# A change to a kernel

A Trainium2 kernel in Tile. Each change is traced through the code before it is run; then its result is given, and at the end why.

## The inputs

From the reference program:

~~~python
D_MODEL = 1024
BATCH = 1
SEQ = 256
DEPTH = 2
CTX_LEN = 256
GRID_W = 64
EPS = 1e-6
ROPE_BASE = 10000.0
Q_BLOCK = 128
MLA_HEADS = 8
MLA_Q_RANK = 384
MLA_KV_RANK = 256
MLA_NOPE = 64
MLA_ROPE = 32
MLA_V = 64
MLA_SCALE = (MLA_NOPE + MLA_ROPE) ** -0.5
GLA_HEADS = 4
GLA_DK = 64
GLA_DV = 128
GLA_GATE_RANK = 16
GLA_GATE_TAU = 16.0
GLA_CHUNK = 64
GLA_QK_W = GLA_HEADS * GLA_DK
GLA_V_W = GLA_HEADS * GLA_DV
NA_HEADS = 8
NA_HEAD_DIM = 64
NA_KH = 8
NA_KW = 16
NA_W = NA_HEADS * NA_HEAD_DIM
NA_SCALE = NA_HEAD_DIM ** -0.5
FFN_HIDDEN = ((8 * D_MODEL + 3 * 256 - 1) // (3 * 256)) * 256
N_BRANCH = 3
MLA_OUT_W = MLA_HEADS * MLA_V
A_SPLITS = (MLA_Q_RANK, MLA_KV_RANK, MLA_ROPE)
B_SPLITS = (GLA_QK_W, GLA_QK_W, GLA_V_W, GLA_V_W, GLA_GATE_RANK, GLA_GATE_RANK)
C_SPLITS = (NA_W, NA_W, NA_W)
GROUP_SPLITS = (sum(A_SPLITS), sum(B_SPLITS), sum(C_SPLITS), N_BRANCH * D_MODEL)
IN_WIDTH = sum(GROUP_SPLITS)
kernel_name = "hybrid_mla_gla_natten_adaln_trunk"
~~~

The reference program's inputs, by name, type and shape:

~~~text
x: float32 [1, 256, 1024]
c: float32 [1, 1024]
ctx: float32 [1, 256, 1024]
c_ctx: float32 [1024]
w_mod: float32 [2, 1024, 6144]
b_mod: float32 [2, 6144]
norm1_w: float32 [2, 1024]
w_in: float32 [2, 1024, 6848]
mla_q_norm_w: float32 [2, 384]
mla_kv_norm_w: float32 [2, 256]
mla_w_q_up: float32 [2, 384, 768]
mla_w_kv_up: float32 [2, 256, 1024]
gla_w_gate_f: float32 [2, 16, 256]
gla_b_gate_f: float32 [2, 256]
gla_w_gate_b: float32 [2, 16, 256]
gla_b_gate_b: float32 [2, 256]
gla_norm_w: float32 [2, 128]
na_rpb: float32 [2, 8, 15, 31]
w_a_o: float32 [2, 512, 1024]
w_b_o: float32 [2, 512, 1024]
w_c_o: float32 [2, 512, 1024]
w_out: float32 [2, 1024, 1024]
norm2_w: float32 [2, 1024]
w_ffn_in: float32 [2, 1024, 5632]
w_ffn_out: float32 [2, 2816, 1024]
final_norm_w: float32 [1024]
~~~

## The kernel

This version passes the check below. Parts that the changes do not touch are left out, as marked.

~~~python
from contextlib import ExitStack
import numpy as np
import concourse.bass as bass
import concourse.tile as tile
from concourse import mybir
from concourse._compat import with_exitstack
F32 = mybir.dt.float32
F32R = mybir.dt.float32r
I32 = mybir.dt.int32
U32 = mybir.dt.uint32
AF = mybir.ActivationFunctionType
ALU = mybir.AluOpType
AX = mybir.AxisListType
L = 2
D = 1024
KD = 8
NT = 512
EPS = 1e-6
MLA_SCALE = 96.0 ** -0.5
HID = 22
CAPS = {"s": 70, "raw": 3, "hi": 3, "lo": 3, "wm": 2, "sm": 24, "b": 8}
# ... lines 22 to 28 stand in the diff
def layer_units(l):
    u = []
    z = 0
    for i in range(3):
        u.append(("in", [(k, z + 128 * i, 128) for k in range(8)]))
    for i in range(2):
        u.append(("in", [(k, 384 + 128 * i, 128) for k in range(8)]))
    u.append(("misc", None))
    for n in range(EARLY):
        u.append(("in", [(k, 3776 + 128 * n, 128) for k in range(8)]))
    qt = []
    for a in range(2):
        qt += [("n", 4 * a), ("n", 4 * a + 2), ("r", 4 * a)]
    for i in range(3):
        u.append(("qup", qt[2 * i : 2 * i + 2]))
    u.append(("kup", None))
    u.append(("vup", None))
    for c0 in (2752, 2240):
        for i in range(4):
            u.append(("in", [(k, c0 + 128 * i, 128) for k in range(8)]))
    for g in range(2):
        for half in range(2):
            u.append(("in", [(4 * half + k, 3264 + 256 * g, 256) for k in range(4)]))
    for br, mat in ((0, "a"), (2, "c"), (1, "b")):
        if br == 2:
            for i in range(2):
                u.append(("in", [(k, 672 + 128 * i, 128) for k in range(8)]))
            for i in range(2):
                u.append(("in", [(k, 928 + 128 * i, 128) for k in range(8)]))
            for c0 in (1184, 1696):
                for g in range(2):
                    for half in range(2):
                        u.append(("in", [(4 * half + k, c0 + 256 * g, 256) for k in range(4)]))
        for n in range(0, 8, 2):
            if br or n >= EARLY:
                u.append(("in", [(k, 3776 + 1024 * br + 128 * n, 128) for k in range(8)]))
            u.append((mat, [(k, 128 * (n + j), 128) for j in range(2) for k in range(4)]))
            if br or n >= EARLY:
                u.append(("in", [(k, 3776 + 1024 * br + 128 * (n + 1), 128) for k in range(8)]))
    for n in range(8):
        u.append(("out", [(k, 128 * n, 128) for k in range(8)]))
    for gi, (j0, j1) in enumerate(GROUPS):
        for j in range(j0, j1):
            u.append(("f1", [(k, 128 * j, 128) for k in range(8)]))
            u.append(("f1", [(k, 2816 + 128 * j, 128) for k in range(8)]))
# ... lines 74 to 85 left out
class _View:
# ... lines 87 to 89 left out
    def shape(self):
        return [self.p1 - self.p0] + list(self.cols.shape)
# ... lines 92 to 146 left out
TABLE = {AF.Exp: 0, AF.Tanh: 0, AF.Ln: 5, AF.Silu: 18}
SEM = {("pe", "pe"): 0.0, ("act", "act"): 130.0, ("dve", "dve"): 125.0, ("act", "dve"): 140.0, ("dve", "act"): 140.0,
       ("pe", "act"): 210.0, ("pe", "dve"): 210.0, ("act", "pe"): 230.0, ("dve", "pe"): 230.0}
class _Plan:
# ... lines 151 to 154 left out
    def tile(self, tag, shape, dtype, name, space="sbuf"):
# ... lines 156 to 161 left out
    def record(self, eng, name, args, kw):
# ... lines 163 to 166 left out
        if "out" in kw:
            w.append(kw["out"])
            rest = list(args)
        else:
            w.append(args[0])
            rest = list(args[1:])
# ... lines 173 to 213 left out
        if eng == "pe":
            self.last_pe = op.idx
            rows = w[0].p1 - w[0].p0
            if name == "matmul" and r[0].dtype == F32 and rows <= 64:
                if self.lead and w[0].p0 not in self.lead:
                    op.cost = 56.0 if rows > 32 else 27.0
                    self.lead.add(w[0].p0)
# ... lines 221 to 227 left out
    def price(eng, name, w, r, kw):
# ... lines 229 to 242 left out
        if eng == "act":
            c = (50 if psum else 95) + 0.833 * n
            for k in ("bias", "scale"):
# ... lines 246 to 254 left out
    def schedule(self):
# ... lines 256 to 338 left out
        while done < n:
# ... lines 340 to 386 left out
            for x in list(wake):
# ... lines 388 to 444 left out
def tile_trunk(ctx: ExitStack, tc: tile.TileContext, xin, wst, wm0, wmt, cbc_in, ct_in, cols_in, fin_in,
# ... lines 446 to 449 left out
    def slab(name, dt=F32, shape=None):
        return nc.tile("s", shape or [128, 512], dt, name)
    def wtile(tag, name, dt=F32, shape=None):
        return nc.tile(tag, shape or [128, 1024], dt, name)
    def small(name):
        return nc.tile("sm", [128, 8], F32, name)
    def bank(name, shape=None):
        return nc.tile("b", shape or [128, 512], F32, name, "psum")
    if True:
# ... lines 459 to 479 left out
        def take(n_units=1):
            r = []
            for i in range(state["pos"], state["pos"] + n_units):
                idx, n = seq[i]
                raw = wtile("raw", f"raw{i}")
                nc.sync.dma_start(raw[:, :n], wst[idx, :, :n])
                hi = wtile("hi", f"hi{i}", F32R)
                lo = wtile("lo", f"lo{i}", F32R)
                split_to(hi[:, :n], lo[:, :n], raw[:, :n])
                r.append((hi, lo))
            state["pos"] += n_units
            return r if n_units > 1 else r[0]
# ... lines 492 to 500 left out
        for k in range(KD):
# ... lines 502 to 513 left out
        zero, one = zc[:, 0:1], zc[:, 1:2]
        warm = slab("warm")
        nc.vector.memset(warm, 0.0)
        wps = bank("warm", [128, 512])
        for _ in range(3):
            nc.tensor.matmul(wps, warm[:, 0:128], warm, start=True, stop=True)
        nc.scalar.activation(zc[:, 2:3], zero, AF.Silu, bias=zero)
# ... lines 521 to 523 left out
        def mod_finish(l, chunk, vs=(0, 1)):
            s = slice(8 * chunk, 8 * chunk + 8)
            for v in vs:
                nc.vector.tensor_tensor(out=md[l][:, v, s], in0=md[l][:, v, s], in1=cols[l][:, 21 + 8 * chunk : 29 + 8 * chunk], op=ALU.add)
                if chunk in (1, 4):
                    w = 0 if chunk == 1 else 1
                    nc.vector.scalar_tensor_tensor(out=Acol[l][:, v, 8 * w : 8 * w + 8], in0=md[l][:, v, s], scalar=1.0,
                                                   in1=cols[l][:, 8 * w : 8 * w + 8], op0=ALU.add, op1=ALU.mult)
# ... lines 532 to 534 left out
        def mod_jobs(l, chunks, vs):
            jobs = []
            tiles = {}
            def load(m):
                t = wtile("wm", f"wm{l}_{m}")
# ... lines 540 to 557 left out
        def drive(mains, filler=None, ftotal=1.0, mods=()):
            total = float(sum(c for c, _ in mains))
            done, fdone = 0.0, 0.0
            mods = list(mods)
            nm, mi = len(mods), 0
            for _, g in mains:
                for c in g():
                    done += c
                    while filler is not None and fdone < ftotal * done / total:
                        f = next(filler, None)
                        if f is None:
                            filler = None
                        else:
                            fdone += f
                    nc.pinned = True
                    while mi < nm and mi < nm * done / total:
                        mods[mi]()
                        mi += 1
                    nc.pinned = False
            if filler is not None:
                for _ in filler:
                    pass
            while mi < nm:
                mods[mi]()
                mi += 1
        def gemm(ps, lhs, rhs, ks, width):
            n = len(ks)
            c = 0
            for i, k in enumerate(ks):
                lh, ll = lhs(k)
                rh, rl = rhs(k)
                nc.tensor.matmul(ps, lh, rh, start=(i == 0), stop=False)
                nc.tensor.matmul(ps, lh, rl, start=False, stop=False)
                nc.tensor.matmul(ps, ll, rh, start=False, stop=(i == n - 1))
                c += 3 * max(107, width * 0.42)
                if i % 2 == 1 and i < n - 1:
                    yield c
                    c = 0
            yield c
        def split_to(hi, lo, src):
            nc.scalar.copy(hi, src)
            nc.vector.tensor_tensor(out=lo, in0=src, in1=hi.bitcast(F32), op=ALU.subtract)
        def rsqrt(src, scale, n, name):
            v = small(name + "v")[:, :n]
            a = small(name + "a")[:, :n]
            b = small(name + "b")[:, :n]
            y = small(name + "y")[:, :n]
            nc.vector.tensor_scalar(out=v, in0=src, scalar1=scale, scalar2=EPS, op0=ALU.mult, op1=ALU.add)
            nc.vector.tensor_scalar(out=y.bitcast(I32), in0=v.bitcast(I32), scalar1=-0.5, scalar2=float(0x5F3759DF), op0=ALU.mult, op1=ALU.add)
            for _ in range(3):
                nc.vector.tensor_tensor(out=a, in0=y, in1=y, op=ALU.mult)
                nc.vector.scalar_tensor_tensor(out=b, in0=a, scalar=-0.5, in1=v, op0=ALU.mult, op1=ALU.mult)
                nc.vector.scalar_tensor_tensor(out=y, in0=b, scalar=1.5, in1=y, op0=ALU.add, op1=ALU.mult)
            return y
        def rstd(accs, n, scale, name):
            ps = bank(name + "p", [128, 512])
# ... lines 614 to 617 left out
        def spread(y, n, name):
# ... lines 619 to 621 left out
            bc = bank(name + "b", [128, 512])
            nc.tensor.matmul(bc[:, :n], ones, dg[:, :n], start=True, stop=True)
            return bc
        def rstd_bc(accs, n, scale, name, res):
            y = rstd(accs, n, scale, name)
            yield 900
            res.append(spread(y, n, name))
            yield 900
        def square_acc(accs, src, i, n, name, apart=True):
            t = slab(name)[:, : src.shape[-1]]
            nc.scalar.activation(t, src, AF.Square, bias=zero)
            if 0 < i < n - 1 or (i == n - 1 and not apart):
                nc.vector.tensor_tensor(out=accs[0], in0=accs[0], in1=t, op=ALU.add)
            else:
                accs.append(t)
        def norm_mod(l, which, v, c0, n, acc, hs, uh, ul, name, res=None):
            res = [] if res is None else res
            yield from rstd_bc(acc, n, 1.0 / D, name, res)
            bc = res[0]
            sh0 = 0 if which == 0 else 24
            for k in range(KD):
                t = slab(f"{name}t{k}")[:, :n]
                hi, lo, sh = uh[k][:, c0 : c0 + n], ul[k][:, c0 : c0 + n], md[l][:, v, sh0 + k : sh0 + k + 1]
                nc.vector.scalar_tensor_tensor(out=t, in0=hs[k][:, c0 : c0 + n], scalar=Acol[l][:, v, 8 * which + k : 8 * which + k + 1],
                                               in1=bc[:, :n], op0=ALU.mult, op1=ALU.mult)
                nc.scalar.activation(hi, t, AF.Identity, bias=sh)
                nc.vector.scalar_tensor_tensor(out=lo, in0=t, scalar=sh, in1=hi.bitcast(F32), op0=ALU.add, op1=ALU.subtract)
            yield 100
        def softmax_items(lat_only, S_fn, V, heads, bias_fn, fin_fn, name):
            items = [(hp, s, q, e) for hp in range(heads // 2) for s in range(1 if lat_only else 2) for q in range(2) for e in range(2)]
            P, PT, PO = {}, {}, {}
            def st_S(it):
# ... lines 654 to 657 left out
                ps = bank(f"{name}s{hh}_{s}_{q}", [128, 512])
# ... lines 659 to 661 left out
                m = small("m")
                nc.vector.tensor_reduce(out=m[:, 1:2], in_=ps[:, :nk], op=ALU.max, axis=AX.X, negate=True)
                p = slab(f"{name}p{hh}_{s}_{q}")
                nc.scalar.activation(p[:, :nk], ps[:, :nk], AF.Exp, bias=m[:, 1:2], accum_out=m[:, 2:3])
# ... lines 666 to 669 left out
            def st_T(it):
# ... lines 671 to 675 left out
                ps = bank(f"{name}t{hp}_{s}_{q}_{e}", [128, 4, 128])
                for k in range(n):
                    nc.tensor.transpose(ps[:, k], p[:, 128 * k : 128 * k + 128], ident)
                for a in range(n // 2):
                    nc.scalar.copy(PT[hp, s, e][a][:, :, 128 * q : 128 * q + 128], ps[:, 2 * a : 2 * a + 2])
                return 107 * n
            def st_O(hp, s):
                n = 4 if s == 0 else 2
                if s == 0:
                    PO[hp] = bank(f"{name}o{hp}")
                pt = [PT.pop((hp, s, e)) for e in range(2)]
                for k in range(n):
                    for e in range(2):
                        c = 128 * hp + 64 * e
                        nc.tensor.matmul(PO[hp][64 * e : 64 * e + 64, 256 * s : 256 * s + 256], V[2 * s + k][:, c : c + 64], pt[e][k // 2][:, k % 2],
                                         start=(k == 0), stop=(k == n - 1))
                if s == 1 or lat_only:
                    w = 256 if lat_only else 512
                    fin_fn(hp, PO.pop(hp)[:, :w], w)
                return 429 * n
            n = len(items)
            pend = []
            for i in range(n + 4):
                if i < n:
                    yield st_S(items[i])
                if 2 <= i < n + 2:
                    it = items[i - 2]
                    yield st_T(it)
                    if it[2] == 1 and it[3] == 1:
                        pend.append((i + 1, it[0], it[1]))
                if pend and pend[0][0] <= i:
                    _, hp, s = pend.pop(0)
                    yield st_O(hp, s)
            for _, hp, s in pend:
                yield st_O(hp, s)
        NF = 5
        fw, fr = {}, {}
        wrow = {}
        def x_mod(k, v):
            c = slice(256 * v, 256 * v + 256)
            nc.scalar.activation(xt[k][:, c], xt[k][:, c], AF.Identity, scale=Acol[0][:, v, k : k + 1], bias=md[0][:, v, k : k + 1])
        def load_rows(k):
            for half in range(2):
                i = 2 * k + half
                if k >= KD - VMODS:
                    wrow[k, half] = wtile(VTAGS[i - 2 * (KD - VMODS)], f"wm0_{i}")
                    nc.sync.dma_start(wrow[k, half], wmt[0, 8 * (1 - half) + k])
                elif i < 9:
                    t = wtile(("raw", "hi", "lo")[i % 3], f"wmr{i}", shape=[128, 4, 256])
                    nc.sync.dma_start(t, wm0[k, half])
                    wrow[k, half] = [t[:, j] for j in range(4)]
                else:
                    t = [slab(f"wmr{i}{e}", shape=[128, 2, 256]) for e in "ab"]
                    for e in range(2):
                        nc.sync.dma_start(t[e], wm0[k, half, :, 2 * e : 2 * e + 2])
                    wrow[k, half] = [t[j // 2][:, j % 2] for j in range(4)]
        def load_first(half):
            for i in range(NF):
                t = slab(f"fr{i}")
                nc.sync.dma_start(t, wst[i, :, 512 * half : 512 * half + 512])
                fr[i, half] = t
        def split_first(half):
            for i in range(NF):
                hi, lo = slab(f"fh{i}", F32R), slab(f"fl{i}", F32R)
                split_to(hi, lo, fr.pop((i, half)))
                fw[i, half] = (hi, lo)
        def row_mods(k):
            c = cols[0]
            if k >= KD - VMODS:
                for half in range(2):
                    m = 8 * (1 - half) + k
                    for v in range(2):
                        nc.vector.scalar_tensor_tensor(out=junk, in0=wrow[k, half], scalar=1.0, in1=cbc[:, v], op0=ALU.mult, op1=ALU.mult,
                                                       accum_out=md[0][:, v, m : m + 1])
                    nc.vector.tensor_scalar(out=md[0][:, :, m], in0=md[0][:, :, m], scalar1=c[:, 21 + m : 22 + m], scalar2=None, op0=ALU.add)
                nc.vector.tensor_scalar(out=Acol[0][:, :, k], in0=md[0][:, :, 8 + k], scalar1=1.0, scalar2=c[:, k : k + 1], op0=ALU.add, op1=ALU.mult)
                return
            ps = bank(f"mr{k}", [128, 512])
            for half in range(2):
                for j in range(4):
                    nc.tensor.matmul(ps[32 * j : 32 * j + 32, 0:256], ctp[:, 4 * half + j], wrow[k, half][j], start=(half == 0), stop=(half == 1))
            row = slab(f"mrow{k}")
            nc.scalar.copy(row[:, 0:256], ps[:, 0:256])
            pt = bank(f"mt{k}", [128, 2, 2])
            for i in range(2):
                nc.tensor.matmul(pt[:, i], row[:, 128 * i : 128 * i + 128], sel, start=True, stop=True)
            nc.vector.tensor_scalar(out=md[0][:, :, 8 + k], in0=pt[:, 0], scalar1=c[:, 29 + k : 30 + k], scalar2=None, op0=ALU.add)
            nc.vector.tensor_scalar(out=Acol[0][:, :, k], in0=md[0][:, :, 8 + k], scalar1=1.0, scalar2=c[:, k : k + 1], op0=ALU.add, op1=ALU.mult)
            nc.vector.tensor_scalar(out=md[0][:, :, k], in0=pt[:, 1], scalar1=c[:, 21 + k : 22 + k], scalar2=None, op0=ALU.add)
        uh = [slab(f"uh0_{k}", F32R) for k in range(KD)]
        ul = [slab(f"ul0_{k}", F32R) for k in range(KD)]
        xt = [None] * KD
# ... lines 768 to 772 left out
        nc.scalar.activation(cbc[:, 0], cbc[:, 0], AF.Silu, bias=zero)
        nc.scalar.activation(cbc[:, 1], cbc[:, 1], AF.Silu, bias=zero)
# ... lines 775 to 780 left out
        for k in range(KD):
            square_acc(accs, h[k], k, KD, f"sq0_{k}")
# ... lines 783 to 793 left out
        nc.scalar.activation(ctp[:, :, 0:2], ct, AF.Silu, bias=zero)
        sel = small("sel")[:, 0:2]
        nc.vector.tensor_tensor(out=sel, in0=ident[:, 0:2], in1=ident[:, 32:34], op=ALU.add)
        for i in (64, 96):
            nc.vector.tensor_tensor(out=sel, in0=sel, in1=ident[:, i : i + 2], op=ALU.add)
# ... lines 799 to 803 left out
        zps = [bank(f"zf{i}") for i in range(NF)]
        for k in range(KD):
# ... lines 806 to 808 left out
            if k + 1 < KD:
# ... lines 810 to 819 left out
            if k + 1 < KD:
                x_scaled(k + 1)
            split_to(uh[k], ul[k], xt[k])
            ws = [[x[:, 128 * (k % 4) : 128 * (k % 4) + 128] for x in fw[i, k // 4]] for i in range(NF)]
            for i in range(NF):
                nc.tensor.matmul(zps[i], ws[i][0], uh[k], start=(k == 0), stop=False)
                nc.tensor.matmul(zps[i], ws[i][1], uh[k], start=False, stop=False)
            for i in range(NF):
                nc.tensor.matmul(zps[i], ws[i][0], ul[k], start=False, stop=(k == KD - 1))
# ... lines 829 to 834 left out
        for l in range(L):
            last = l == L - 1
            NQ = 256 if last else 512
# ... lines 838 to 841 left out
            nc.scalar.copy(gw[0:98], gwr[0:98])
            nc.vector.tensor_scalar(out=gwr[64:98], in0=gwr[64:98], scalar1=const[64:98, 2048:2049], scalar2=None, op0=ALU.mult)
            nc.vector.scalar_tensor_tensor(out=gw[64:98], in0=gw[64:98].bitcast(F32), scalar=const[64:98, 2049:2050], in1=gwr[64:98],
                                           op0=ALU.mult, op1=ALU.add)
# ... lines 846 to 848 left out
            def fm(n, evac, nk=8, hi=uh, lo=ul, cols_n=128):
                def g():
                    w = take()
                    ps = bank("z")
                    yield from gemm(ps[:cols_n, :n], lambda k: (w[0][:, cols_n * k : cols_n * (k + 1)], w[1][:, cols_n * k : cols_n * (k + 1)]),
                                    lambda k: (hi[k][:, :n], lo[k][:, :n]), range(nk), n)
                    evac(ps)
                return (nk * 3 * max(107, n * 0.42), g)
            def tm(ntok, evac):
                def g():
                    w = take(2)
                    for t in range(ntok):
                        ps = bank("zt")
                        yield from gemm(ps[:, :256], lambda k: (uh[k][:, 128 * t : 128 * t + 128], ul[k][:, 128 * t : 128 * t + 128]),
                                        lambda k: (w[k // 4][0][:, 256 * (k % 4) : 256 * (k % 4) + 256], w[k // 4][1][:, 256 * (k % 4) : 256 * (k % 4) + 256]),
                                        range(8), 256)
                        evac(t, ps)
# ... lines 866 to 868 left out
            def ev_qd(i):
                def e(ps):
                    square_acc(accq, ps[:, :NQ], i, 3, f"sqq{i}", False)
                    t = slab(f"qf{i}")
                    nc.scalar.activation(t[:, :NQ], ps[:, :NQ], AF.Identity, bias=zero, scale=cl[:, 16 + i : 17 + i])
                    qf.append(t)
                return e
            def ev_kd(i):
                def e(ps):
                    square_acc(acck, ps, i, 2, f"sqk{i}", False)
                    t = slab(f"kf{i}")
                    nc.scalar.activation(t, ps, AF.Identity, bias=zero, scale=cl[:, 19 + i : 20 + i])
# ... lines 881 to 884 left out
            def rope(x, r, n):
# ... lines 886 to 889 left out
                nc.vector.tensor_tensor(out=x[r, :256], in0=x[r, :256], in1=sw[r, :256], op=ALU.add)
            def ev_misc(ps):
                nc.scalar.copy(lra[0:32], ps[0:32])
                nc.vector.tensor_tensor(out=lra[32:64], in0=ps[0:32], in1=lra[0:32].bitcast(F32), op=ALU.subtract)
                nc.scalar.copy(lra[64:96], lra[0:32].bitcast(F32))
                nc.scalar.activation(lra[96:98], const[96:98, 1024:1536], AF.Identity, bias=one[96:98], scale=0.0)
# ... lines 896 to 898 left out
                nc.scalar.copy(kr[0:32], x[0:32])
                nc.scalar.copy(kr[32:64], kr[0:32].bitcast(F32))
# ... lines 901 to 903 left out
            def ev_nk(ps):
                a, b, lo = slab("nka", F32R), slab("nkb", F32R), slab("nkl", F32R)
                for t, r, z in ((a, up, dn), (b, dn, up)):
                    nc.scalar.copy(t[r], ps[r])
                    nc.vector.tensor_tensor(out=lo[r], in0=ps[r], in1=t[r].bitcast(F32), op=ALU.subtract)
                    nc.scalar.copy(t[z], t[r].bitcast(F32))
# ... lines 910 to 922 left out
            else:
                drive([fm(NQ, ev_qd(i)) for i in range(3)] + [fm(512, ev_kd(i)) for i in range(2)],
                      filler=fills, ftotal=8000.0)
            qn = [(slab(f"qnh{i}", F32R), slab(f"qnl{i}", F32R)) for i in range(3)]
            kn = [(slab(f"knh{i}", F32R), slab(f"knl{i}", F32R)) for i in range(2)]
            def norms():
                r = []
                yield from rstd_bc(accq, NQ, 1.0 / 384, "nq", r)
                for i in range(3):
                    nc.vector.tensor_tensor(out=qf[i][:, :NQ], in0=qf[i][:, :NQ], in1=r[0][:, :NQ], op=ALU.mult)
                    split_to(qn[i][0][:, :NQ], qn[i][1][:, :NQ], qf[i][:, :NQ])
                yield 500
                r = []
                yield from rstd_bc(acck, 512, 1.0 / 256, "nk", r)
                for i in range(2):
                    nc.vector.tensor_tensor(out=kf[i], in0=kf[i], in1=r[0], op=ALU.mult)
                    split_to(kn[i][0], kn[i][1], kf[i])
                yield 500
            gates = {}
            def ev_gate(key):
                def e(ps):
                    t = slab("gt")
                    nc.scalar.activation(t[:, :NQ], ps[:, :NQ], AF.Tanh, bias=zero, scale=0.5)
                    gates[key] = t
                return e
            drive([fm(512, ev_misc, cols_n=64)] + [fm(NQ, ev_gate((0, n))) for n in range(EARLY)], filler=norms(), ftotal=6500.0)
            q2, qr, k2, kl = {}, {}, {}, {}
            vm = []
            def per_head(d, hh, name):
                if last and hh % 2:
# ... lines 953 to 957 left out
            def qup():
# ... lines 959 to 962 left out
                for i, (kind, h0) in enumerate(tiles):
                    if i % 2 == 0:
                        w = take()
                    o = 384 * (i % 2)
                    ps = bank("qu")
                    yield from gemm(ps[:, :NQ], lambda k: (w[0][:, o + 128 * k : o + 128 * k + 128], w[1][:, o + 128 * k : o + 128 * k + 128]),
# ... lines 969 to 975 left out
                    else:
# ... lines 977 to 979 left out
                        split_to(xh[:, :NQ], xl[:, :NQ], x[:, :NQ])
                        for j in range(4):
# ... lines 982 to 985 left out
                            nc.scalar.copy(t(slice(64, 96)), xh[b, :NQ].bitcast(F32))
            def kup():
                w = take()
                for i in range(4):
                    ps = bank("ku")
                    yield from gemm(ps, lambda k: (w[0][:, 256 * i + 128 * k : 256 * i + 128 * k + 128], w[1][:, 256 * i + 128 * k : 256 * i + 128 * k + 128]),
                                    lambda k: kn[k], range(2), 512)
                    kl[i] = slab("kl", F32R)
                    for j, (r, z) in enumerate(((up, dn), (dn, up))):
                        t = k2[2 * i + j] = slab("k2", F32R)
                        nc.scalar.copy(t[r], ps[r])
                        nc.vector.tensor_tensor(out=kl[i][r], in0=ps[r], in1=t[r].bitcast(F32), op=ALU.subtract)
                        nc.scalar.copy(t[z], t[r].bitcast(F32))
            def vup():
                w = take()
                for t in range(4):
                    ps = bank("vu")
                    yield from gemm(ps, lambda k: (kn[k][0][:, 128 * t : 128 * t + 128], kn[k][1][:, 128 * t : 128 * t + 128]),
                                    lambda k: (w[0][:, 512 * k : 512 * k + 512], w[1][:, 512 * k : 512 * k + 512]), range(2), 512)
                    v = slab(f"vm{t}")
                    nc.scalar.copy(v, ps)
                    vm.append(v)
            drive([(11700, qup), (5200, kup), (5200, vup)])
# ... lines 1009 to 1019 left out
            def ev_v(dst, g):
                def e(t, ps):
                    if dst[t] is None:
                        dst[t] = slab("tv")
                    nc.scalar.copy(dst[t][:, 256 * g : 256 * g + 256], ps[:, :256])
                return e
            def ev_g(g):
                def e(t, ps):
# ... lines 1028 to 1031 left out
                    nc.scalar.activation(th[:, :256], ps[:, :256], AF.Tanh, bias=zero, scale=0.5)
                    nc.vector.scalar_tensor_tensor(out=d, in0=th[:, :256], scalar=1.0, in1=ps[:, :256], op0=ALU.add, op1=ALU.mult)
# ... lines 1034 to 1037 left out
            def ev_dup(dst, i, n, scale):
                def e(ps):
                    for j in range(2):
                        t = slab("gqk")
                        src = ps[64 * j : 64 * j + 64, :n]
                        if scale == 1.0:
                            nc.scalar.copy(t[0:64, :n], src)
# ... lines 1045 to 1050 left out
            def gla_decays():
                las, sp = [], []
                for t in range(4):
                    ps = bank("gz", [128, 512])
# ... lines 1055 to 1057 left out
                    nc.scalar.activation(a, ps, AF.Abs, bias=zero)
                    nc.vector.tensor_scalar(out=la, in0=ps, scalar1=0.0, scalar2=None, op0=ALU.min)
                    nc.scalar.activation(a, a, AF.Exp, bias=zero, scale=-1.0)
                    las.append(la)
                    sp.append(a)
                    yield 860
                for la, a in zip(las, sp):
                    nc.scalar.activation(a, a, AF.Ln, bias=one)
                    nc.vector.tensor_tensor(out=la, in0=la, in1=a, op=ALU.subtract)
                yield las
            dec = const_tile([128, 4, 8], F32, "dec", f"dec{l}")
            def gla_prep(las):
                for hh in range(4):
                    ps = bank("gc", [128, 512])
# ... lines 1072 to 1076 left out
                    nc.scalar.activation(ec, ps, AF.Exp, bias=zero)
                    nc.scalar.activation(ei, ps, AF.Exp, bias=zero, scale=-1.0)
# ... lines 1079 to 1083 left out
                    yield 1800
            def fin_A(i, ps, w):
                yA[0][i], yA[1][i] = slab("yah", F32R), slab("yal", F32R)
                split_to(yA[0][i][:, :w], yA[1][i][:, :w], ps)
            def fill1():
                yield from softmax_items(last, mla_S, vm, 8, None, fin_A, "ma")
            mains = [fm(512, ev_nk) for _ in range(4)] + [fm(NQ, ev_nq) for _ in range(4)] + [tm(4, ev_v(nv, g)) for g in range(2)]
            if l == 0:
                mods = mod_jobs(0, (2, 3, 4, 5), (0, 1))
            else:
                mods = mod_jobs(1, (2, 3, 4, 5), (0,))
            drive(mains, filler=fill1(), ftotal=52000.0 if not last else 34000.0, mods=mods[:12])
            macc = [None] * 8
            mh, ml = [None] * 8, [None] * 8
            def merge(bi, y):
                def pair():
                    early = cnt[0] < EARLY and bi == 0
                    if not early:
                        yield from fm(NQ, ev_gate((bi, cnt[0])))[1]()
                    wpj = take()
                    for j in range(2):
                        n = cnt[0]
                        cnt[0] += 1
                        if j == 1 and not early:
                            yield from fm(NQ, ev_gate((bi, n)))[1]()
                        ps = bank("proj")
                        o = 512 * j
                        yield from gemm(ps[:, :NQ], lambda k: (wpj[0][:, o + 128 * k : o + 128 * k + 128], wpj[1][:, o + 128 * k : o + 128 * k + 128]),
                                        lambda k: (y[0][k][:, :NQ], y[1][k][:, :NQ]), range(4), NQ)
                        gt = gates.pop((bi, n))
                        if bi == 0:
                            macc[n] = slab("macc")
                            nc.vector.scalar_tensor_tensor(out=macc[n][:, :NQ], in0=gt[:, :NQ], scalar=1.0, in1=ps[:, :NQ], op0=ALU.add, op1=ALU.mult)
                        else:
                            nc.vector.scalar_tensor_tensor(out=gt[:, :NQ], in0=gt[:, :NQ], scalar=1.0, in1=ps[:, :NQ], op0=ALU.add, op1=ALU.mult)
                            nc.vector.tensor_tensor(out=macc[n][:, :NQ], in0=macc[n][:, :NQ], in1=gt[:, :NQ], op=ALU.add)
                        if bi == 2:
                            mh[n], ml[n] = slab("mh", F32R), slab("ml", F32R)
                            split_to(mh[n][:, :NQ], ml[n][:, :NQ], macc[n][:, :NQ])
# ... lines 1123 to 1135 left out
            def na_bias(ps, hh, q):
# ... lines 1137 to 1140 left out
                nc.vector.tensor_tensor(out=ps[:, :256], in0=ps[:, :256], in1=nbias[hh][:, q], op=ALU.add)
            def fin_C(i, ps, w):
                yCf[i] = slab("ycf")
                nc.scalar.copy(yCf[i][:, :w], ps)
            def fill2():
                yield from softmax_items(last, na_S, nv, 8, na_bias, fin_C, "na")
            mains = merge(0, yA)
            mains += [fm(NQ, ev_dup(qq, i, NQ, 0.125)) for i in range(2)] + [fm(512, ev_dup(kk, i, 512, 1.0)) for i in range(2)]
            drive(mains, filler=fill2(), ftotal=52000.0 if not last else 34000.0, mods=mods[12:20])
            yB = ([None] * 4, [None] * 4)
            def gla():
                las = None
                for r in gla_decays():
                    if isinstance(r, list):
                        las = r
                    else:
                        yield r
                yield from gla_prep(las)
# ... lines 1159 to 1166 left out
                ctx_out = not last
                def kv(t):
                    ps = bank("gkt", [128, 4, 128])
# ... lines 1170 to 1172 left out
                    nc.scalar.copy(kt, ps)
                    yield 430
                    for half in range(2):
                        r = slice(64 * half, 64 * half + 64)
                        c = 2 * t + half
                        pk = bank("gkv", [128, 4, 128])
# ... lines 1179 to 1184 left out
                        yield 860
                def att(t):
                    w = slice(128 * t, 128 * t + 128)
                    a = slab("gatt")
                    for d in range(2):
                        r = slice(64 * d, 64 * d + 64)
                        ps = bank("gat", [128, 4, 128])
# ... lines 1192 to 1194 left out
                        yield 860
                    nc.vector.tensor_tensor(out=a, in0=bufs[0], in1=bufs[1], op=ALU.add)
# ... lines 1197 to 1199 left out
                def scan(cs_f, cs_b, Sp, first):
# ... lines 1201 to 1204 left out
                    for cf, cb in zip(cs_f, cs_b):
                        for d, c in ((0, cf), (1, cb)):
# ... lines 1207 to 1209 left out
                            else:
# ... lines 1211 to 1213 left out
                                else:
                                    for hh in range(4):
                                        nc.vector.scalar_tensor_tensor(out=Sp[c][r, hh], in0=src[r, hh], scalar=dec[r, hh, cp_ : cp_ + 1],
                                                                       in1=kvs[cp_][r, hh], op0=ALU.mult, op1=ALU.add)
                            st[d] = (Sp[c], c)
                    return (st[0], st[1])
                def o_tile(t):
                    po = bank("go", [128, 4, 128])
                    for hh in range(4):
                        nc.tensor.matmul(po[:, hh], atts[t][:, 128 * hh : 128 * hh + 128], gv[t][:, 128 * hh : 128 * hh + 128], start=True, stop=False)
                        for half in range(2):
                            c = 2 * t + half
                            nc.tensor.matmul(po[64 * half : 64 * half + 64, hh], qq[hh][:, 64 * c : 64 * c + 64], Sp[c][:, hh], start=False, stop=True)
                    ss = small("gss")
                    jk = slab("gjk")
                    for hh in range(4):
                        nc.scalar.activation(jk[:, 128 * hh : 128 * hh + 128], po[:, hh], AF.Square, bias=zero, accum_out=ss[:, hh : hh + 1])
# ... lines 1231 to 1238 left out
                for cf in ([4, 5, 6, 7], [0, 1, 2, 3]):
                    tt = (cf[0] // 2, cf[0] // 2 + 1)
                    for t in tt:
                        yield from kv(t)
                        if t in ts:
                            yield from att(t)
                    st = scan(cf, cf[::-1], Sp, st)
                    for t in tt:
                        if t in ts:
                            o_tile(t)
                            yield 2600
# ... lines 1250 to 1252 left out
                for hh in range(4):
                    ps = bank("gyT", [128, 4, 128])
# ... lines 1255 to 1257 left out
                    split_to(yB[0][hh][:, :NQ], yB[1][hh][:, :NQ], ps.rearrange("p a b -> p (a b)")[:, :NQ])
                    yield 430
            nc.vector.tensor_scalar(out=gn, in0=gn, scalar1=0.5, scalar2=None, op0=ALU.mult)
            def split_C():
                for i in range(4):
                    yC[0][i], yC[1][i] = slab("ych", F32R), slab("ycl", F32R)
                    split_to(yC[0][i][:, :NQ], yC[1][i][:, :NQ], yCf[i][:, :NQ])
                    yCf[i] = None
                yield 1
            mains = [tm(4, ev_v(gv, g)) for g in range(2)] + [tm(nq, ev_g(g)) for g in range(2)]
            drive(mains + [(1, split_C)] + merge(1, yC), filler=gla(), ftotal=42000.0 if not last else 28000.0, mods=mods[20:26])
            drive(merge(2, yB), mods=mods[26:])
            if not last:
                h = []
                for k in range(KD):
                    t = slab(f"h{k}")
                    nc.sync.dma_start(t, xin[k])
                    h.append(t)
            acc2 = ([], [])
            uh = [slab(f"uf{k}", F32R) for k in range(KD)]
            ul = [slab(f"ug{k}", F32R) for k in range(KD)]
            def resid(n, ps, c0, w, col, acc, nm):
                nc.vector.scalar_tensor_tensor(out=h[n][:, c0 : c0 + w], in0=ps, scalar=col, in1=h[n][:, c0 : c0 + w], op0=ALU.mult, op1=ALU.add)
                if acc is not None:
                    square_acc(acc, h[n][:, c0 : c0 + w], n, KD, nm, last or c0 > 0)
            def wout(v, acc):
                c0 = 256 * v
                def mk(n):
                    def g():
                        w = take()
                        ps = bank("wo")
                        yield from gemm(ps[:, :256], lambda k: (w[0][:, 128 * k : 128 * k + 128], w[1][:, 128 * k : 128 * k + 128]),
                                        lambda k: (mh[k][:, c0 : c0 + 256], ml[k][:, c0 : c0 + 256]), range(8), 256)
                        resid(n, ps[:, :256], c0, 256, gh[l][:, v, n : n + 1], acc, "n2sq")
                        if last:
                            raw_mod(n)
                    return g
                return [(2600, mk(n)) for n in range(8)]
            if last:
                rh = [slab(f"rh{k}", F32R) for k in range(KD)]
                rl = [slab(f"rl{k}", F32R) for k in range(KD)]
            def raw_mod(k):
                a, sh = Acol[l][:, 0, 8 + k : 9 + k], md[l][:, 0, 24 + k : 26 + k]
                nc.scalar.activation(rh[k][:, 256:258], sh, AF.Identity, bias=zero)
                nc.vector.tensor_tensor(out=rl[k][:, 256:258], in0=sh, in1=rh[k][:, 256:258].bitcast(F32), op=ALU.subtract)
                nc.scalar.activation(rh[k][:, :256], h[k][:, :256], AF.Identity, bias=zero, scale=a)
                nc.vector.scalar_tensor_tensor(out=rl[k][:, :256], in0=h[k][:, :256], scalar=a, in1=rh[k][:, :256].bitcast(F32),
                                               op0=ALU.mult, op1=ALU.subtract)
            drive(wout(0, acc2[0]))
            if not last:
                drive(wout(1, acc2[1]), filler=norm_mod(l, 1, 0, 0, 256, acc2[0], h, uh, ul, f"n2l{l}"), ftotal=4000.0)
                pend = norm_mod(l, 1, 1, 256, 256, acc2[1], h, uh, ul, f"n2c{l}")
            else:
                rbc = []
                for _ in norm_mod(l, 1, 0, 0, 256, acc2[0], h, uh, ul, f"n2l{l}", rbc):
                    pass
                pend = None
                rn = slab("rn")
# ... lines 1316 to 1351 stand in the diff
                    wt = take()
                    ps = bank("fo")
                    yield from gemm(ps[:, c0 : c0 + w], lambda j: (wt[0][:, 128 * (j - j0) : 128 * (j - j0) + 128], wt[1][:, 128 * (j - j0) : 128 * (j - j0) + 128]),
                                    lambda j: (hid[j][0][:, c0 : c0 + w], hid[j][1][:, c0 : c0 + w]), range(j0, j1), w)
                    for v in range(2):
                        a, b = max(c0, 256 * v), min(c0 + w, 256 * v + 256)
                        if b > a:
# ... lines 1359 to 1366 stand in the diff
            drive([ffn_in_tile(j) for j in range(8, 15)], mods=mods[6:12])
            drive([ffn_out_tile(1, n, 0, NQ, None) for n in range(8)])
            for j in range(8, 15):
                del hid[j]
            drive([ffn_in_tile(j) for j in range(15, 22)], mods=mods[12:])
            acc1 = ([], [])
            drive([ffn_out_tile(2, n, 0, 256, acc1[0]) for n in range(8)])
            if not last:
                uh2 = [slab(f"uh1_{k}", F32R) for k in range(KD)]
                ul2 = [slab(f"ul1_{k}", F32R) for k in range(KD)]
                drive([ffn_out_tile(2, n, 256, 256, acc1[1]) for n in range(8)],
                      filler=norm_mod(l + 1, 0, 0, 0, 256, acc1[0], h, uh2, ul2, "n1l"), ftotal=4000.0)
                pre = norm_mod(l + 1, 0, 1, 256, 256, acc1[1], h, uh2, ul2, "n1c")
                uh, ul = uh2, ul2
        fdiag = []
        for i in range(2):
            t = slab(f"fdiag{i}")
            for k in range(4):
                nc.vector.tensor_scalar(out=t[:, 128 * k : 128 * k + 128], in0=ident, scalar1=fin[:, 4 * i + k : 4 * i + k + 1], scalar2=None, op0=ALU.mult)
            fdiag.append(t)
        po = [[bank(f"fin{j}_{i}") for i in range(2)] for j in range(2)]
        y = rstd(acc1[0], 256, 1.0 / D, "nf")
        for k in range(KD):
            c = slice(128 * (k % 4), 128 * (k % 4) + 128)
            for j in range(2):
                nc.tensor.matmul(po[j][k // 4][:, c], h[k][:, 128 * j : 128 * j + 128], fdiag[k // 4][:, c], start=True, stop=True)
        for j in range(2):
            for i in range(2):
                t = slab(f"o{j}_{i}")
                if i == 0:
                    nc.scalar.activation(t, po[j][i], AF.Copy, scale=y[:, j : j + 1])
                else:
                    nc.vector.tensor_scalar(out=t, in0=po[j][i], scalar1=y[:, j : j + 1], scalar2=None, op0=ALU.mult)
                nc.sync.dma_start(out[128 * j : 128 * j + 128, 512 * i : 512 * i + 512], t)
    sb = ctx.enter_context(tc.tile_pool(name="sb", bufs=1))
    ps = ctx.enter_context(tc.tile_pool(name="ps", bufs=1, space=bass.MemoryType.PSUM))
    nc.emit(tc.nc, tc, sb, ps)
def _constants(np):
    p = np.arange(128)
    c = np.zeros((128, 2050), np.float32)
    c[:, 0:128] = np.eye(128)
    c[:, 128:256] = 1.0
# ... lines 1409 to 1424 left out
def _layout(np, inp):
# ... lines 1426 to 1458 left out
    wm = f["w_mod"]
    a["wm0"] = wm[0][:, :2048].reshape(2, 4, 128, 2, 8, 128)[:, :, :, ::-1].transpose(4, 0, 2, 1, 3, 5).reshape(8, 2, 128, 4, 256)
    a["wmt"] = wm.transpose(0, 2, 1).reshape(L, 48, 128, 1024)
# ... lines 1462 to 1488 left out
def kernel(**inputs):
# ... lines 1490 to 1492 left out
    from concourse import mybir as _mybir
    from concourse.bass_utils import run_bass_kernel_spmd as _run
# ... lines 1495 to 1507 left out
~~~

## The check

Each version is built for the chip and then run in the instruction-level simulator with its race detector on. The run must end, and the outputs must be finite and agree with the reference within bounds. A version can fail by a data race, a semaphore race, a deadlock, NaN or inf, wrong values, a read of memory that it has not written, or a refusal by the build. The simulator fills memory that was never written with NaN and refuses most reads of bytes that still belong to an earlier tile. Tile gives a tile its slot at its first write; tiles of one tag take their slots in the order in which the code first writes them, while other ready work may be reordered; a deadlock over slots is found when the kernel is built.

## Change 1, to the kernel above

~~~diff
--- before.py
+++ after.py
@@ -22,7 +22,8 @@
 HORIZON = {"s": 30000.0, "b": 12000.0, "sm": 20000.0}
 SWITCH = 3000.0
 EARLY = 4
-RAW = 2
+RAW = 3
+FT0 = 4000.0
 VMODS = 1
 VTAGS = ("wm", "wm")
 GROUPS = ((0, 8), (8, 15), (15, 22))
@@ -1316,36 +1317,48 @@
                 nc.scalar.copy(rn[:, :256], rbc[0][:, :256])
             mh = ml = macc = None
             hid = {}
+            def ffn_gemm(ws, ps, c0, w, raw):
+                ah, al = (rh, rl) if raw else (uh, ul)
+                return gemm(ps[:, c0 : c0 + w], lambda k: (ws[0][:, 128 * k : 128 * k + 128], ws[1][:, 128 * k : 128 * k + 128]),
+                            lambda k: (ah[k][:, c0 : c0 + w], al[k][:, c0 : c0 + w]), range(8), w)
+            def ffn_hidden(j, pgt, pu, raw):
+                hh, hl = slab("hh", F32R), slab("hl", F32R)
+                t = slab("ft")
+                if raw:
+                    sc = small("rsc")
+                    nc.scalar.copy(sc[:, 0:1], pgt[:, 256:257])
+                    nc.vector.tensor_copy(sc[:, 1:2], pu[:, 256:257])
+                    g, u = slab("rg"), slab("ru")
+                    nc.vector.tensor_tensor(out=g[:, :256], in0=pgt[:, :256], in1=rn[:, :256], op=ALU.mult)
+                    nc.scalar.activation(t[:, :256], g[:, :256], AF.Silu, bias=sc[:, 0:1])
+                    nc.vector.tensor_tensor(out=u[:, :256], in0=pu[:, :256], in1=rn[:, :256], op=ALU.mult)
+                    nc.vector.scalar_tensor_tensor(out=t[:, :256], in0=u[:, :256], scalar=sc[:, 1:2], in1=t[:, :256], op0=ALU.add, op1=ALU.mult)
+                else:
+                    nc.scalar.activation(t[:, :NQ], pgt[:, :NQ], AF.Silu, bias=zero)
+                    nc.vector.tensor_tensor(out=t[:, :NQ], in0=t[:, :NQ], in1=pu[:, :NQ], op=ALU.mult)
+                split_to(hh[:, :NQ], hl[:, :NQ], t[:, :NQ])
+                hid[j] = (hh, hl)
             def ffn_in_tile(j):
                 def g():
                     wg, wu = take(2)
                     pgt, pu = bank("fg"), bank("fu")
-                    halves = [(0, 256), (256, 256)] if (j == 0 and not last) else [(0, NQ)]
-                    hh, hl = slab("hh", F32R), slab("hl", F32R)
-                    t = slab("ft")
                     raw = last and j < RAW
-                    if raw:
-                        halves = [(0, 258)]
-                    ah, al = (rh, rl) if raw else (uh, ul)
-                    for c0, w in halves:
-                        for ww, ps in ((wg, pgt), (wu, pu)):
-                            yield from gemm(ps[:, c0 : c0 + w], lambda k: (ww[0][:, 128 * k : 128 * k + 128], ww[1][:, 128 * k : 128 * k + 128]),
-                                            lambda k: (ah[k][:, c0 : c0 + w], al[k][:, c0 : c0 + w]), range(8), w)
-                    if raw:
-                        sc = small("rsc")
-                        nc.scalar.copy(sc[:, 0:1], pgt[:, 256:257])
-                        nc.vector.tensor_copy(sc[:, 1:2], pu[:, 256:257])
-                        g, u = slab("rg"), slab("ru")
-                        nc.vector.tensor_tensor(out=g[:, :256], in0=pgt[:, :256], in1=rn[:, :256], op=ALU.mult)
-                        nc.scalar.activation(t[:, :256], g[:, :256], AF.Silu, bias=sc[:, 0:1])
-                        nc.vector.tensor_tensor(out=u[:, :256], in0=pu[:, :256], in1=rn[:, :256], op=ALU.mult)
-                        nc.vector.scalar_tensor_tensor(out=t[:, :256], in0=u[:, :256], scalar=sc[:, 1:2], in1=t[:, :256], op0=ALU.add, op1=ALU.mult)
-                    else:
-                        nc.scalar.activation(t[:, :NQ], pgt[:, :NQ], AF.Silu, bias=zero)
-                        nc.vector.tensor_tensor(out=t[:, :NQ], in0=t[:, :NQ], in1=pu[:, :NQ], op=ALU.mult)
-                    split_to(hh[:, :NQ], hl[:, :NQ], t[:, :NQ])
-                    hid[j] = (hh, hl)
+                    for ww, ps in ((wg, pgt), (wu, pu)):
+                        yield from ffn_gemm(ww, ps, 0, 258 if raw else NQ, raw)
+                    ffn_hidden(j, pgt, pu, raw)
                 return (48 * max(107, NQ * 0.42), g)
+            def ffn_in_first():
+                def g():
+                    ws = list(take(2)) + [take()]
+                    ps = [bank(n) for n in ("fg", "fu", "fg")]
+                    for c0 in (0, 256):
+                        for i in range(3):
+                            yield from ffn_gemm(ws[i], ps[i], c0, 256, False)
+                    ffn_hidden(0, ps[0], ps[1], False)
+                    wu, pu = take(), bank("fu")
+                    yield from ffn_gemm(wu, pu, 0, 512, False)
+                    ffn_hidden(1, ps[2], pu, False)
+                return (96 * 215, g)
             def ffn_out_tile(gi, n, c0, w, acc):
                 j0, j1 = GROUPS[gi]
                 def g():
@@ -1359,8 +1372,11 @@
                             resid(n, ps[:, a:b], a, b - a, md[l][:, v, 40 + n : 41 + n], acc, "n1sq")
                 return ((j1 - j0) * 3 * max(107, w * 0.42), g)
             mods = mod_jobs(1, (0, 1), (0, 1)) if l == 0 else []
-            drive([ffn_in_tile(0)], filler=pend, ftotal=8000.0)
-            drive([ffn_in_tile(j) for j in range(1, 8)], mods=mods[:6])
+            if last:
+                drive([ffn_in_tile(j) for j in range(8)])
+            else:
+                drive([ffn_in_first()], filler=pend, ftotal=FT0)
+                drive([ffn_in_tile(j) for j in range(2, 8)], mods=mods[:6])
             drive([ffn_out_tile(0, n, 0, NQ, None) for n in range(8)])
             for j in range(0, 8):
                 del hid[j]
~~~

### Trace

1. The hunks, in order.
 - Constants: `RAW` goes from 2 to 3, and `FT0 = 4000.0` is new.
 - `ffn_gemm`: a helper that yields a `gemm` over `rh/rl` or `uh/ul`, columns `c0 : c0 + w`.
 - `ffn_hidden`: the evacuation, moved out of `ffn_in_tile`; tags `s` (`hh`, `hl`, `ft`, `rg`, `ru`) and `sm` (`rsc`).
 - `ffn_in_tile`: the two-half case for `j == 0` is gone.
 - `ffn_in_first`: new. It covers tiles 0 and 1 of layer 0, holding three weight units (tags `raw`, `hi`, `lo`, 3 slots each) and banks `fg`, `fu`, `fg`, then a fourth unit and another `fu`.
 - Drives: the last layer runs `ffn_in_tile(0..7)`. Layer 0 runs `ffn_in_first` with `filler=pend, ftotal=FT0`, then tiles 2 to 7 with `mods[:6]`.

2. `RAW = 3`. Tile 2 of the last layer now reads `rh[k][:, 0:258]` and `rl[k][:, 0:258]`. Does anything leave those bytes unwritten? `raw_mod(n)` is called for all eight `n` in `wout(0, ...)`, and writes `[:, :256]` and `[:, 256:258]` of both. `rn` is copied before `hid = {}`. The output is `ps[:, 0:258]`, 1032 bytes, within a 2 KiB bank. The operands of `ffn_hidden` are those of the removed block under the same names. It closes.

3. Order of the weight units. `layer_units` appends gate j and then up j for each j. `list(take(2)) + [take()]` takes gate 0, up 0, gate 1; `take()` with one unit returns `r[0]`, a `(hi, lo)` pair, so the list holds three pairs. The later `take()` takes up 1. `ffn_hidden(0, ps[0], ps[1], ...)` gets gate 0 and up 0; `ffn_hidden(1, ps[2], pu, ...)` gets gate 1 and up 1. The sequence matches, and tile 2 starts at gate 2.

4. Slots. Do three units held at once plus a fourth block each other? `CAPS` gives `hi` 3 and `lo` 3. The fourth unit's `hi` needs gate 0's slot, whose last readers are the `i = 0` gemm at `c0 = 256`. Those matmuls stand earlier in the code and need nothing of the fourth unit. No cycle appears. Banks: three held, then a fourth `fu`, with the filler's two banks (`rstd`'s and `spread`'s) passing through: at most six of 8.

5. PSUM flags. Each bank carries a group at columns 0:256, which ends with `stop`, and later a group at 256:512 with its own `start=True`. The Trainium skill's PSUM page says that the first matmul's flag clears the bits of the whole bank, not the data. The first group has had its last matmul by then, so its sums remain. It closes.

6. Who writes `uh[k][:, 256:512]` in layer 0? The slabs are new: `uh = [slab(f"uf{k}", F32R) ...]`. Columns 0:256 come from the filler of `drive(wout(1, ...))`, which `drive` drains at its end. Columns 256:512 come only from `pend = norm_mod(l, 1, 1, 256, 256, ...)`, which is a generator not yet begun when `drive([ffn_in_first()], filler=pend, ftotal=FT0)` starts. Question: are its writes recorded before the reads at `c0 = 256`?

7. The filler by steps. The first `next` runs `rstd` and yields 900. The second runs `spread` and yields 900. Only the third runs `for k in range(KD)` with the activation into `hi` and the subtraction into `lo`, and yields 100. So three calls are needed. `drive` calls `next` while `fdone < ftotal * done / total`, so the third call needs `ftotal * done / total > 1800`.

8. The old numbers. total = 48 × 215.04 = 10322, ftotal = 8000, factor 0.775. A 256-wide gemm charges 3 × 107.52 = 322.56 per k and yields at k = 1, 3, 5 and at the end, so 645.12 four times. The first half was two gemms, 8 yields, done = 5161. The third call needs done > 2323, met at yield 4 (2580). The writes were recorded inside the first half, before any read of columns 256:512.

9. The new numbers. total = 96 × 215 = 20640, ftotal = 4000, factor 0.1938. The first half is three gemms, 12 yields, ending at done = 7741.4.
 - Yield 1: 645 gives 125 > 0; first call, fdone = 900.
 - Yield 7: 4516 gives 875, not enough. Yield 8: 5161 gives 1000 > 900; second call, fdone = 1800.
 - Yield 12: 7741 gives 1500 < 1800, no call. The first half is over.
 - Yield 13: 8387 gives 1625. Yield 14: 9032 gives 1750. No call.
 - Yield 15: 9677 gives 1875 > 1800; third call, and the writes are recorded.

10. What stands before yield 15? Yields 13, 14 and 15 belong to the gemm `i = 0` at `c0 = 256`, each after two values of k. By yield 15 the matmuls for k = 0 to 5 have been recorded, with `rh, rl = uh[k][:, 256:512], ul[k][:, 256:512]`. Their writers are recorded afterwards. Dependencies are taken from the order in which the code makes the accesses: a read ahead of the write gives an edge that holds the write back until after the read, not the reverse. No wait makes the matmul see the normalised values.

11. Could something else have filled those bytes? `uf` and `ug` have no other writer in the printed code. The `uh` of the layer's start is other tiles; the name was rebound. The slots are among 70 of tag `s`, used many times in layer 0, so the columns hold another tile's old data, or nothing. The refusal covers this read.

12. The recorder's body (`_Plan.record`, `schedule`) is partly left out. Whether it reorders work matters little: no true dependency from that write to that read exists for it to honour. Later gemms (`i = 1`, `i = 2`, up 1) come after yield 15 and read written data.

13. The remaining drives. `mods[:6]` now goes with tiles 2 to 7; `mods[6:12]` follows as before. `hid[0]` and `hid[1]` are set before `del hid[j]`. In the last layer `pend` is `None` and `mods` is empty, so nothing is lost there.

14. Weighing. The halved `ftotal` and doubled total slow the filler fourfold while the first half is only half as long again. The third filler step therefore lands 3 yields too late, on every schedule, in layer 0. The forecast is a read of the second half of `uh` and `ul` before it was written, for k = 0 to 5; wrong values or NaN would only follow if that read were let through.

Verdict before the run: it reads memory that it has not written, or goes out of bounds (chance of passing: 4 in 100).

### Result

The version read memory that it had not written, or went out of bounds.

~~~text
RuntimeError: Attempt to read data for sbuf tensor uf0_5929 (id: 922) accessed memory that's potentially conflicting with
  - macc_2573 (line 443, id: 452)
~~~

## Trying a fix

Step 9, with steps 6 and 10, found this fault: `uf0_5929` (id 922) is `uh[0]`, read before the filler wrote its second half, while `macc_2573` (line 443, id 452) is the earlier tile on those bytes. A repair must make `FT0` exceed about 4799.

~~~diff
--- before.py
+++ after.py
@@ -24,5 +24,5 @@
 EARLY = 4
 RAW = 3
-FT0 = 4000.0
+FT0 = 8000.0
 VMODS = 1
 VTAGS = ("wm", "wm")
~~~

With 8000 the factor is 0.3876. The calls fall at yields 1, 4 and 8, since the third needs `done` above 4644 and yield 8 has 5161. Columns 256:512 are thus recorded before yield 12 ends the first half. Slot demands stay the same: three weight units and at most five banks in that half, of 8. The remaining risk is a second fault hidden in `ffn_in_first` or in the third raw tile. Chance of passing: 92 in 100.

The patched version passed the check.

The pass confirms that the third filler call, now at yield 8, comes before the second pass. The patch cures the fault. A chip run was not made. It gives up the slower pace that 4000.0 set. "A repair must make `FT0` exceed about 4799" is too strong: that holds with total 20640 and this filler, while draining `pend` between the passes would also do. `RAW = 3` was never tested alone.

## Why change 1 failed

The deciding rule is from the code: the read is recorded ahead of its write, so nothing makes it wait. Before the change, 8000 over 10322 put the writes at yield 4 of the 8 in the first half, so a true dependency held the second half's matmuls. The simulator refuses the early read; a chip would probably multiply the stale bytes (inferred, not run).

The trace in hindsight. Step 9 decided it. Recounted, 1500 at yield 12, 1750 at 14 and 1875 at 15 all hold.

One step has a false detail. Step 5 says "Each bank carries a group at columns 0:256" and later one at 256:512. Three banks do; the second `fu` bank carries a single 512-wide group, from `ffn_gemm(wu, pu, 0, 512, False)`.

The result settles step 11's "another tile's old data, or nothing" for `uf0`: the message names an earlier tile. Step 12 rested on the left-out body of the recorder; the message agrees with its conclusion. No second fault showed, and the patched version passed.

To carry over. When a producer is a filler paced by a budget ratio, and a change alters the budget, the total or the length of the first pass, recount at which yield the producing step runs and compare it with the yield after which its first consumer is recorded.
